# A change to a kernel

A Trainium2 kernel in raw Bass. Each change is traced through the code before it is run; then its result is given, and at the end why.

## The inputs

From the reference program:

~~~python
D_MODEL = 1024
BATCH = 1
SEQ = 512
DEPTH = 1
NSA_HEADS = 8
NSA_KV_HEADS = 2
NSA_HEAD_DIM = 64
NSA_GROUP = NSA_HEADS // NSA_KV_HEADS
NSA_WIDTH = NSA_HEADS * NSA_HEAD_DIM
CMP_BLOCK = 32
CMP_STRIDE = 16
SLC_BLOCK = 64
SLC_TOPK = 16
WINDOW = 512
Q_BLOCK = 128
FORCE_SCORE = 1e4
NEG_INF = -1e30
RWKV_HEADS = 8
RWKV_HEAD_DIM = 64
RWKV_WIDTH = RWKV_HEADS * RWKV_HEAD_DIM
DECAY_RANK = 64
ICLR_RANK = 64
VRES_RANK = 32
GATE_RANK = 128
LNX_EPS = 1e-5 * RWKV_HEAD_DIM
D_FF = 2816
CONV_WIDTH = 3
EPS = 1e-6
NSA_Q_COLS = NSA_WIDTH
NSA_KV_COLS = NSA_KV_HEADS * NSA_HEAD_DIM
NSA_GATE_COLS = NSA_HEADS * 3
RWKV_SPLITS = (RWKV_WIDTH, RWKV_WIDTH, RWKV_WIDTH, DECAY_RANK, ICLR_RANK, GATE_RANK)
RWKV_COLS = sum(RWKV_SPLITS)
MERGE_COLS = 2 * D_MODEL
IN_SPLITS = (NSA_Q_COLS, NSA_KV_COLS, NSA_KV_COLS, NSA_KV_COLS, NSA_KV_COLS, NSA_KV_COLS, NSA_KV_COLS, NSA_GATE_COLS, RWKV_COLS, MERGE_COLS)
IN_COLS = sum(IN_SPLITS)
N_ATT_GROUPS = 3
ATT_HEADS_PER_GROUP = 4
def setup_inputs(seed=0):
    out = dict(first_inputs(seed))
    for name, value in second_inputs(seed + 1).items():
        if name != "x":
            out[name + "_2"] = value
    return out
def setup_inputs(seed=0):
    import zlib
    import numpy as np
    out = dict(_drawn_inputs(seed))
    spreads = {}
    factors = {'qk_gain': 3.752,
     'rwkv_k_k': 14.975,
     'rwkv_ln_b': 3.709,
     'conv_b_2': 8.0,
     'mlstm_i_bias_2': 64.0,
     'ffn2_pre_g_2': 2.734,
     'ffn2_post_g_2': 3.935}
    for name, (base, spread) in spreads.items():
        noise = np.random.default_rng([zlib.crc32(name.encode()), seed]).standard_normal(out[name].shape)
        drawn = base * np.exp(spread * noise) if base else spread * noise
        out[name] = __import__('jax').numpy.asarray(drawn.astype(out[name].dtype))
    for name, factor in factors.items():
        out[name] = (out[name] * factor).astype(out[name].dtype)
    return out
~~~

## The kernel

This version passes the check below. Parts that the changes do not touch are left out, as marked.

~~~python
from contextlib import ExitStack
import numpy as np
import concourse.bass as bass
from concourse import mybir
F32 = mybir.dt.float32
F32R = mybir.dt.float32r
ACT = mybir.ActivationFunctionType
ALU = mybir.AluOpType
AX = mybir.AxisListType
T = 512
D = 1024
KD = D // 128
FF = 2816
KF = FF // 128
TB = T // 128
EPS = 1e-6
NEG = -1e30
NH, NG, DH = 8, 2, 64
NC = 31
A_UNITS = 11
R_TILES = 14
M_TILES = 16
LNX_EPS = 1e-5 * 64
DECAY = float(np.exp(-0.5))
STAGES = [("nsa", A_UNITS), ("rwkv_merge", R_TILES + M_TILES), ("proj", 8), ("out1", 8),
          ("up1", 2 * KF), ("down1", 24), ("up2", 2 * KF), ("down2", 24),
          ("mix", 85), ("branch", 12), ("out2", 8), ("up3", 2 * KF), ("down3", 24)]
FIRST = {}
_n = 0
for _name, _count in STAGES:
    FIRST[_name] = _n
    _n += _count
UNITS = _n
PARAMS = [("norm_mix", 8), ("norm_ffn", 8), ("mu", 14), ("w0", 4), ("a0", 4), ("k_k", 4), ("k_a", 4),
          ("r_k", 4), ("ln_w", 4), ("ln_b", 4), ("qk_gain", 4), ("ffn_conv", 3 * 2 * KF),
          ("ffn1_pre", 8), ("ffn1_post", 8), ("mix_pre", 8), ("conv_w", 64), ("conv_b", 16),
          ("head_g", 8), ("mix_post", 8), ("ffn2_pre", 8), ("ffn2_post", 8)]
COL = {}
_n = 0
for _name, _count in PARAMS:
# ... lines 41 to 46 stand in the diff
        assert per % 2 == 0
        self.at, self.turn, self.per = at, turn, per
        self.slot = at % 2
    def value(self, more=0):
        n = self.at + more
        return n if self.turn is None else self.turn * self.per + n
    def half(self):
        n = self.at // 2
        return n if self.turn is None else self.turn * (self.per // 2) + n
    def __add__(self, n):
        return Index(self.at + n, self.turn, self.per)
def build_program(nc, io):
    ctx = ExitStack()
    def sb(name, shape, dt=F32, scope=ctx):
        return scope.enter_context(nc.sbuf_tensor(name, shape, dt))
    sems = {}
    def sem(name):
        if name not in sems:
            sems[name] = ctx.enter_context(nc.semaphore(name))
        return sems[name]
    with ctx:
        raw = sb("raw", [128, 2, 1024])
        w_hi = sb("w_hi", [128, 2, 1024], F32R)
        w_lo = sb("w_lo", [128, 2, 1024], F32R)
        x = sb("x", [128, KD, T])
        h_hi = sb("h_hi", [128, KD, T], F32R)
        h_lo = sb("h_lo", [128, KD, T], F32R)
        tmp = sb("tmp", [128, 8, T])
        par = sb("par", [128, NPAR])
        ident = sb("ident", [128, 128])
        blk64 = sb("blk64", [128, 128])
        idd = sb("idd", [128, 64])
        sel = sb("sel", [128, 8])
        rst = sb("rst", [128, T])
        eps, lnx_eps = sel[:, 3:4], sel[:, 4:5]
        psum = ctx.enter_context(nc.psum_tensor("psum", [128, 8, 512], F32))
        z1 = ExitStack()
        zm = sb("zm", [128, R_TILES + M_TILES, T + 1], scope=z1)
        masks1 = sb("masks1", [128, 512 + 128 + 128 + 512 + 256], scope=z1)
        causal = masks1[:, 0:512]
        cmp_add = masks1[:, 512:640].rearrange("p (b n) -> p b n", b=TB)
        cmp_mul = masks1[:, 640:768].rearrange("p (b n) -> p b n", b=TB)
        kinds = masks1[:, 768:1536].rearrange("p (a n) -> p a n", a=6)
# ... lines 90 to 128 left out
        inv = sb("inv", [128, 2, 2, 64], scope=rw)
        dd = sb("dd", [128, 2, 2, 2, 64], scope=rw)
        de = sb("de", [128, 2, 2, 2, 64], scope=rw)
        gt = sb("gt", [128, 2, 2, 64], scope=rw)
        pt = sb("pt", [128, 2, 2, 64], scope=rw)
        ql = sb("ql", [128, 2, 2, 64], scope=rw)
        st = sb("st", [128, 8, 64], scope=rw)
        omm = sb("omm", [128, 20], scope=rw)
        rs = sb("rs", [128, 64], scope=rw)
        l_end = sb("l_end", [128, 4, 8], scope=rw)
        keep = causal
        z_k = zm[:, 4:8].rearrange("p a t -> p (a t)")
        z_rank = zm[:, 12:14].rearrange("p a t -> p (a t)")
        lora_flat = lora[:].rearrange("p a t -> p (a t)")
        sc = [t.rearrange("p (h n) -> p h n", h=2) for t in (z_k[:, 0:640], z_k[:, 640:1280], z_k[:, 1280:1920],
                                                             z_rank[:, 0:640])]
        tm = [tm_all[:, n] for n in range(4)]
        wm_pair = (wm2[:], lora_flat[:, 0:768].rearrange("p (c h n) -> p c h n", c=2, h=2))
        wm = [wm_pair[n // 2][:, n % 2] for n in range(4)]
        rw.close()
        ys = ExitStack()
        y_hi = sb("y_hi", [128, KD, T], F32R, scope=ys)
        y_lo = sb("y_lo", [128, KD, T], F32R, scope=ys)
        ys.close()
        z1.close()
        ffn = ExitStack()
        sq = sb("sq", [128, 2, T], scope=ffn)
        acc = sb("acc", [128, T], scope=ffn)
        gap = sb("gap", [128, 5, T], scope=ffn)
        hid_hi = sb("hid_hi", [128, KF, T], F32R, scope=ffn)
        hid_lo = sb("hid_lo", [128, KF, T], F32R, scope=ffn)
        ffn.close()
        z2 = ExitStack()
        gates = sb("gates", [128, 16, T], scope=z2)
        att_o = sb("att_o", [128, 4, T], scope=z2)
        mo = sb("mo", [128, KD, T], scope=z2)
        mask_t = sb("mask_t", [128, 128], scope=z2)
        ones128 = sb("ones128", [128, 128], scope=z2)
        par_if = sb("par_if", [4, 2], scope=z2)
        att = ExitStack()
        qk_st = sb("qk_st", [128, 6, T], scope=att)
        v_tm = sb("v_tm", [128, 3, TB, 129], scope=att)
# ... lines 171 to 176 stand in the diff
        att_pT = sb("att_pT", [128, 768], scope=att)
        att_small = sb("att_small", [128, 2, 4], scope=att)
        att_rcp = sb("att_rcp", [128, 1], scope=att)
        att.close()
        ml = ExitStack()
        ml_qk = sb("ml_qk", [128, 4, T], scope=ml)
        ml_v = sb("ml_v", [128, TB, 257], scope=ml)
        ml_o = sb("ml_o", [128, 2, T], scope=ml)
        ml_e = sb("ml_e", [128, 1280], scope=ml)
        ml_w = sb("ml_w", [128, 1280], scope=ml)
        ml_hn = sb("ml_hn", [128, TB, 256], scope=ml)
        ml_dg = sb("ml_dg", [128, T], scope=ml)
        ml_col = sb("ml_col", [128, 8], scope=ml)
        ml_small = sb("ml_small", [128, 16], scope=ml)
        c_row = sb("c_row", [4, T], scope=ml)
        nmu_row = sb("nmu_row", [4, T], scope=ml)
        em_row = sb("em_row", [4, T], scope=ml)
        sel4 = sb("sel4", [4, 4, T], scope=ml)
        selh = sb("selh", [4, 128], scope=ml)
        rows, b_row, zero_row = tmp[0:4, 0:4], tmp[0:4, 6], tmp[0:4, 7]
        ml.close()
        br = ExitStack()
        ah_hi = sb("ah_hi", [128, 4, T], F32R, scope=br)
        ah_lo = sb("ah_lo", [128, 4, T], F32R, scope=br)
        y2_hi = sb("y2_hi", [128, KD, T], F32R, scope=br)
        y2_lo = sb("y2_lo", [128, KD, T], F32R, scope=br)
        br.close()
        z2.close()
        block = ctx.enter_context(nc.Block())
        p0 = psum[:, 0]
        p1 = psum[:, 1]
        p2 = psum[:, 2]
        p3 = psum[:, 3]
        p4 = psum[:, 4]
        p5 = psum[:, 5]
        p6 = psum[:, 6]
        p7 = psum[:, 7]
        ML_AT = ((0, 512), (512, 896), (1024, 1280), (896, 1024))
        ml_s_ps = (psum[:, 5], psum[:, 6, 0:384], psum[:, 7, 0:256], psum[:, 6, 384:512])
        def half(n):
            return slice(64 * n, 64 * n + 64)
        def tok(n):
# ... lines 219 to 258 left out
        def _(pool):
# ... lines 260 to 269 left out
            def residual(m, ks):
                for k in ks:
                    pool.wait_ge(sem("post_scaled"), KD * m + k + 1)
                    pool.tensor_tensor(x[:, k], x[:, k], tmp[:, k], ALU.add).then_inc(sem("x_added"), 1)
# ... lines 274 to 282 left out
        def _(pe):
            def mm(out, lhsT, rhs, start=True, stop=True):
                return pe.matmul(out, lhsT, rhs, start=start, stop=stop)
# ... lines 286 to 295 left out
            def open_bank(o):
                if o.at >= 2 or o.turn is not None:
                    pe.wait_ge(sem(f"freed{o.slot}"), o.half())
# ... lines 299 to 314 left out
            def stat_of_acc(a):
                pe.wait_ge(sem("acc_done"), 9 * a + 9)
                mm(p2, ones, acc[:]).then_inc(sem("stat_sum"), 1)
            def first_unit(g, o, r, nset):
                open_unit(g)
                open_bank(o)
                for k in range(KD):
# ... lines 322 to 324 left out
                    last = mm(p2, ones, tmp[:, k], k == 0, k == KD - 1)
# ... lines 326 to 354 left out
            for n in range(4):
                for b in range(TB):
                    last = mm(p2[:, 8 * n + 2 * b:8 * n + 2 * b + 2], sq_nsa[n][:, tok(b)], sel[:, 0:2])
# ... lines 358 to 374 left out
            pe.wait_ge(sem("freed0"), 6)
# ... lines 376 to 381 left out
            for b in range(TB):
                last = pe.transpose(p2[:, tok(b)], u[:, 10, tok(b)], ident[:])
# ... lines 384 to 401 left out
            for n in range(8):
                last = pe.transpose((p2, p7)[n // 4][:, tok(n % 4)], s_cmp[:, tok(n)], ident[:])
# ... lines 404 to 444 left out
            def loop_part(t, ks):
# ... lines 446 to 448 left out
                if ks[0] == 0:
                    open_unit(w)
                    pe.wait_ge(sem(f"freed{(w + -1).slot}"), (w + -1).half() + 1)
# ... lines 452 to 488 left out
            for c in range(4):
                bank_w, bank_a, bank_g = ((p2, p3, p4), (p5, p6, p7))[c % 2]
# ... lines 491 to 499 left out
            for i in range(4):
                pe.wait_ge(sem("head_squared"), i + 2)
                for b in range(TB):
                    last = mm(p2[:, 8 * i + 2 * b:8 * i + 2 * b + 2], tmp[:, 2 * i + 1, tok(b)], sel[:, 0:2])
# ... lines 504 to 513 left out
            def turn_chunk(n):
# ... lines 515 to 517 left out
                for q, src in enumerate((a_t[:, i], tmp[:, 2 * i], dw[:, i], zm[:, 8 + i])):
                    last = pe.transpose(p2[:, tok(q)], src[:, tok(c)], ident[:])
# ... lines 520 to 534 left out
            def chunk_values(n):
# ... lines 536 to 538 left out
                for h in range(2):
                    for e in range(2):
                        last = mm(p2[half(e), half(h)], sc[k][half(e), h, 128:192], tm[k][half(e), 2, half(h)])
# ... lines 542 to 676 left out
            def pair_sums(i):
# ... lines 678 to 680 left out
                mm((p2, p4)[i % 2], blk64[:], o_rwkv[:, i]).then_inc(sem("y_mean"), 1)
# ... lines 682 to 691 left out
            def pair_spread(i):
# ... lines 693 to 697 left out
                last = spread_heads((p6, p2, p4, p6)[i], rs, 32 + 8 * i)
# ... lines 699 to 716 left out
            with pe.Fori(0, 4) as i:
                for c in range(2):
                    g = Index(FIRST["proj"] + c, i, 2)
                    open_unit(g)
                    open_bank(g)
                    pe.wait_ge(sem(f"freed_b{c}"), i)
                    for n in range(0, 8, 4):
                        bank = psum[:, g.slot] if n == 0 else psum[:, 2 + c]
                        for k in range(n, n + 4):
                            pe.wait_ge(sem("h_ready"), 8 + k + 1)
                            mm_hi(bank, g.slot, k, h_hi[:, k], h_lo[:, k], k == n)
                        open_low(g, n // 4)
                        for k in range(n, n + 4):
                            last = mm_lo(bank, g.slot, k, h_hi[:, k], k == n + 3)
                    last.then_inc(sem("unit_used"), 1)
            with pe.Fori(0, 4) as i:
                for c in range(2):
                    g = Index(FIRST["out1"] + c, i, 2)
                    unit(g, g, y_hi, y_lo, ("y_ready", 0))
            def ffn_mm(f, hset, up, down, o, stat=None):
                if stat is None:
                    first_unit(Index(FIRST[up]), Index(o), 6, hset)
                else:
                    unit(Index(FIRST[up]), Index(o), h_hi, h_lo, ("h_ready", 8 * hset))
                    stat_of_acc(stat)
                unit(Index(FIRST[up] + 1), Index(o + 1), h_hi, h_lo)
                with pe.Fori(0, KF - 1) as i:
                    for c in range(2):
                        unit(Index(FIRST[up] + 2 + c, i, 2), Index(o + 2 + c, i, 2), h_hi, h_lo)
                with pe.Fori(0, 4) as i:
                    for c in range(2):
                        for n in range(3):
                            unit(Index(FIRST[down] + 3 * c + n, i, 6), Index(o + 2 * KF + c, i, 2),
                                 hid_hi[:, 8 * n:], hid_lo[:, 8 * n:], ("hid_ready", KF * f + 8 * n),
                                 ks=range(8 if n < 2 else KF - 16),
                                 start=0 if n == 0 else -1, stop=KF - 17 if n == 2 else 99)
            ffn_mm(0, 2, "up1", "down1", 57, 0)
            ffn_mm(1, 3, "up2", "down2", 109, 1)
            stat_of_acc(2)
            first_unit(Index(FIRST["mix"]), Index(161), 4, 4)
            with pe.Fori(0, 2) as i:
                for q in range(2):
# ... lines 759 to 773 stand in the diff
                        pe.wait_ge(sem("v_tm_ready"), 3 * hh + n)
                        if n == 0:
                            pe.wait_ge(sem("att_out"), 4 * hh)
                        for b in range(TB):
                            last = pe.transpose(p3[:, tok(b)], tmp[:, 4 + n, tok(b)], ident[:])
                        last.then_inc(sem("v_tm_done"), 1)
                    def att_scores(r):
                        if r:
                            pe.wait_ge(sem("att_nb"), 4 * hh + r)
                        else:
                            pe.wait_ge(sem("roped"), 6 * hh + 6)
                        mm(p4, qk_st[:, 0, tok(r)], qk_st[:, 3])
                        for n in (1, 2):
                            last = mm(p5[:, tok(n - 1)], qk_st[:, n, tok(r)], qk_st[:, 3 + n, tok(r)])
                        last.then_inc(sem("att_scores"), 1)
                    def att_turn(r):
                        pe.wait_ge(sem("att_exp"), 4 * hh + r + 1)
                        pe.wait_ge(sem("att_pt_a"), 4 * hh + r)
                        pe.wait_ge(sem("att_pt_b"), 4 * hh + r)
                        for n in range(6):
                            last = pe.transpose((p6[:, tok(n)] if n < 4 else p7[:, tok(n - 4)]),
                                                att_p[:, r % 2, tok(n)], ident[:])
                        last.then_inc(sem("att_tm"), 1)
                    def att_pv(r):
                        pe.wait_ge(sem("att_pt_a"), 4 * hh + r + 1)
                        pe.wait_ge(sem("att_pt_b"), 4 * hh + r + 1)
                        pe.wait_ge(sem("att_normed"), 4 * hh + r)
                        for n in range(6):
                            v = v_tm[:, 0, n] if n < 4 else v_tm[:, n - 3, r]
                            last = mm(p3[:, 0:129], att_pT[:, tok(n)], v, n == 0, n == 5)
                        last.then_inc(sem("att_pv"), 1)
                    def att_back(r):
                        pe.wait_ge(sem("att_normed"), 4 * hh + r + 1)
                        pe.wait_ge(sem("att_out"), 4 * hh + r)
# ... lines 808 to 815 stand in the diff
                            att_scores(0)
                    v_blocks(2)
                    for r in range(4):
                        c, k = 9 + r // 2, 4 * (r % 2)
                        if r < 3:
                            att_scores(r + 1)
                        unit(gu + c, ou + c, h_hi, h_lo, ks=range(k, k + 2))
                        att_turn(r)
                        unit(gu + c, ou + c, h_hi, h_lo, ks=range(k + 2, k + 4))
                        if r:
                            att_back(r - 1)
                        if r == 0:
                            pe.wait_ge(sem("v_tm_ready"), 3 * hh + 3)
                        att_pv(r)
                    unit(gu + 11, ou + 11, h_hi, h_lo)
                    att_back(3)
            with pe.Fori(0, 4) as i:
                gu, ou = Index(238, i, 10), Index(206, i, 10)
                def val_blocks(n):
                    slot = n % 2
                    pe.wait_ge(sem(f"freed{slot}"), (ou + 4 + n).half() + 1)
                    for b in range(TB):
                        last = pe.transpose((p2, p3)[n][:, tok(b)], tmp[:, 4 + n, tok(b)], ident[:])
                    last.then_inc(sem("ml_v_done"), 1)
                def gate_rows():
                    pe.wait_ge(sem("row_a"), 4)
                    pe.wait_ge(sem("sel_staged"), i + 1)
                    mm(p4, selh[0:4, :], nmu_row[0:4, :])
                    for b in range(TB):
                        mm(p5[:, b:b + 1], c_row[0:4, tok(b)], selh[0:4, 0:1])
                    for b in range(TB):
                        last = mm(p5[:, 4 + b:5 + b], em_row[0:4, tok(b)], selh[0:4, 0:1])
                    last.then_inc(sem("ml_nb"), 1)
                def scores():
                    pe.wait_ge(sem("ml_q_ready"), 4 * i + 4)
                    pe.wait_ge(sem("ml_diag"), i + 1)
                    pe.wait_ge(sem("ml_out"), 2 * i)
                    for b in range(TB):
                        mm(ml_s_ps[b], ml_qk[:, 2, tok(b)], ml_qk[:, 0, 128 * b:T], True, False)
                        last = mm(ml_s_ps[b], ml_qk[:, 3, tok(b)], ml_qk[:, 1, 128 * b:T], False, True)
                    last.then_inc(sem("ml_qk_mm"), 1)
                def sums():
                    pe.wait_ge(sem("ml_w_ready"), i + 1)
# ... lines 859 to 870 left out
                for c in range(10):
                    unit(gu + c, ou + c, h_hi, h_lo)
# ... lines 873 to 904 left out
        def _(act):
# ... lines 906 to 913 left out
            def stat_root(r):
                act.wait_ge(sem("stat_sum"), r + 1)
                act.activation(p3, p2, ACT.Sqrt, bias=eps, scale=1.0 / D).then_inc(sem("stat_root"), 1)
# ... lines 917 to 936 left out
            def square_u(n, m):
                act.wait_ge(sem(f"freed{m % 2}"), m // 2 + 1)
# ... lines 939 to 957 left out
            act.activation(rq[:, 0:32], p2[:, 0:32], ACT.Sqrt, bias=eps, scale=1.0 / DH).then_inc(sem("head_root"), 1)
# ... lines 959 to 970 left out
            act.activation(gate_tm[:], p2.rearrange("p (b n) -> p b n", b=TB)[:, :, 0:24], ACT.Sigmoid)\
# ... lines 972 to 979 left out
            act.activation(pt_cmp[:, 0:512], p2, ACT.Copy).then_inc(sem("cmp_pt"), 1)
# ... lines 981 to 1025 left out
            for c in range(4):
                bank_w, bank_a = ((p2, p3), (p5, p6))[c % 2]
# ... lines 1028 to 1038 left out
            act.activation(rs[:, 0:32], p2[:, 0:32], ACT.Sqrt).then_inc(sem("head_root"), 1)
            for c in range(20, 28):
                high_part(Index(A_UNITS + c))
            def turned(n):
                k = n % 4
                act.wait_ge(sem("tr_done"), n + 1)
                act.activation(tm[k][:, 0], p2[:, 0:128], ACT.Copy, scale=-1.0)
                act.activation(wm[k][:, :, 0:64], p2[:, 128:256].rearrange("p (h k) -> p h k", h=2), ACT.Copy)
                act.activation(tm[k][:, 1:3].rearrange("p a n -> p (a n)"), p2[:, 256:512], ACT.Copy)\
# ... lines 1048 to 1101 left out
            act.wait_ge(sem("freed0"), 21)
# ... lines 1103 to 1119 left out
            def tile_hi(r, a, gains, o, i, c):
                ob = Index(o + c, i, 2)
                act.wait_ge(sem("acc_done"), 9 * a + 1 + 2 * i + c)
                wait_apart(f"freed{ob.slot}", ob.half() + 1, "x_back")
# ... lines 1124 to 1155 left out
            def ffn_act(f, up, o):
                with act.Fori(0, KF) as i:
                    gb, ub = Index(o, i, 2), Index(o + 1, i, 2)
                    if f == 0:
                        for c in range(2):
# ... lines 1161 to 1165 left out
                            if c == 0:
                                wait_apart(f"freed{ob.slot}", ob.half() + 1, "x_back")
                                act.activation(tmp[:, 2], tmp[:, 0], ACT.Silu).then_inc(sem("silu_done"), 1)
                    else:
                        act.wait_ge(sem(f"freed{gb.slot}"), gb.half() + 1)
# ... lines 1171 to 1186 left out
            act.dma_start(rope[:], io["rope"]).then_inc(sem("consts2_in"), 16)
            act.dma_start(rmat[:], io["rmat"]).then_inc(sem("consts2_in"), 16)
            act.dma_start(mask2[:], io["mask2"]).then_inc(sem("consts2_in"), 16)
            act.dma_start(mask_t[:], io["mask_t"]).then_inc(sem("consts2_in"), 16)
            act.dma_start(ones128[:], io["ones"]).then_inc(sem("consts2_in"), 16)
            act.dma_start(par_if[:], io["par_if"]).then_inc(sem("consts2_in"), 16)
            residual_hi(0, "mix_pre")
            stat_root(4)
            with act.Fori(0, 2) as i:
                for q in range(2):
                    hh = 2 * i + q
                    gu = Index(FIRST["mix"] + 11 * q + 2, i, 22)
                    def v_take(n):
                        act.wait_ge(sem("v_tm_done"), 3 * hh + n + 1)
                        act.activation(v_tm[:, n, :, 0:128], p3.rearrange("p (b d) -> p b d", b=TB), ACT.Copy)\
                            .then_inc(sem("v_tm_ready"), 1)
                    def att_exp(r):
                        act.wait_ge(sem("att_nb"), 4 * hh + r + 1)
# ... lines 1205 to 1213 left out
                    for r in range(4):
                        if r < 3:
                            att_exp(r + 1)
                        act.wait_ge(sem("att_tm"), 4 * hh + r + 1)
                        act.wait_ge(sem("att_pv"), 4 * hh + r)
# ... lines 1219 to 1221 left out
            act.wait_ge(sem("att_out"), 16)
# ... lines 1223 to 1232 left out
            with act.Fori(0, 4) as i:
                gu, ou = Index(238, i, 10), Index(206, i, 10)
                for c in range(8):
                    slot = c % 2
                    if c < 4:
# ... lines 1238 to 1241 left out
                        act.wait_ge(sem(f"freed{slot}"), (ou + c).half() + 1)
                        act.activation(ml_qk[:, c], ml_qk[:, c], ACT.Silu).then_inc(sem("ml_q_ready"), 1)
                    if c >= 6:
                        act.wait_ge(sem(f"freed{slot}"), (ou + c).half() + 1)
# ... lines 1246 to 1257 left out
                    if c in (5, 6):
                        n = c - 5
                        act.wait_ge(sem("ml_v_done"), 2 * i + n + 1)
                        act.activation(ml_v[:, :, tok(n)], (p2, p3)[n].rearrange("p (b d) -> p b d", b=TB),
# ... lines 1262 to 1303 left out
        def _(dve):
            def take(g, o, dst):
                dve.wait_ge(sem("unit_used"), g.value(1))
                dve.tensor_tensor(dst, psum[:, o.slot], rst[:], ALU.mult).then_inc(sem(f"freed{o.slot}"), 1)
# ... lines 1308 to 1342 left out
            dve.wait_ge(sem("freed0"), 3)
            dve.wait_ge(sem("freed1"), 3)
            for c in range(2):
                src = u[:, 4 + c].rearrange("p (n s) -> p s n", s=16)
                for m in range(2):
                    last = dve.tensor_tensor(
                        blocks[:, c, 16 * m:16 * m + 16, 0:NC], src[:, :, m:m + NC],
                        cmp_pe[:, c, 16 * m:16 * m + 16].unsqueeze(2).to_broadcast([128, 16, NC]), ALU.add)
# ... lines 1351 to 1398 left out
            dve.tensor_tensor(s_by_b, s_by_b, cmp_add[:, :, 0:NC].unsqueeze(2).to_broadcast([128, TB, 8, NC]), ALU.add)\
                .then_inc(sem("soft_step"), 1)
            dve.wait_ge(sem("soft_step"), 3)
            dve.tensor_reduce(cmp_nb[:], s_by_h, AX.X, ALU.max, negate=True).then_inc(sem("soft_step"), 1)
# ... lines 1403 to 1405 left out
            dve.tensor_tensor(s_by_h, s_by_h, cmp_nb[:].unsqueeze(2).to_broadcast([128, 32, NC]), ALU.add)\
# ... lines 1407 to 1409 left out
            dve.tensor_reduce(cmp_r[:], s_by_h, AX.X, ALU.add).then_inc(sem("soft_step"), 1)
# ... lines 1411 to 1427 left out
            def nsa_max(t):
# ... lines 1429 to 1434 left out
                for g in range(NG):
                    for r in range(2):
                        last = dve.tensor_tensor_reduce(out=att_s[t % 2][2 * g + r][:, 0:n],
                                                        in0=psum[:, 2 + 2 * g + r, 0:n],
                                                        in1=causal[:, 384 - 128 * b:512], scale=1.0, scalar=NEG,
                                                        op0=ALU.add, op1=ALU.max,
# ... lines 1441 to 1451 left out
            def nsa_mix(t):
# ... lines 1453 to 1459 left out
                for r in range(2):
                    for g in range(NG):
                        o = o_acc[:, b, i, g]
                        last = dve.scalar_tensor_tensor(o, sums[:, g, r, 0:DH], soft_r[:, g, r:r + 1], o,
                                                        ALU.mult, ALU.add)
# ... lines 1465 to 1474 left out
            for t in range(16):
# ... lines 1476 to 1479 left out
                if t % 4:
                    w = loop_unit(t)
                    dve.wait_ge(sem("unit_used"), w.value(1))
                    dve.tensor_tensor(zm[:, w.at - A_UNITS, 1:], p0, rst[:], ALU.mult)\
                        .then_inc(sem(f"freed{w.slot}"), 1)
                nsa_mix(t)
            dve.wait_ge(sem("nsa_out"), 16)
            dve.tensor_scalar(omm[:, 0:14], par[:, COL["mu"]:COL["mu"] + 14], -1.0, 1.0, ALU.mult, ALU.add)
            dve.tensor_scalar(omm[:, 14:18], par[:, COL["k_a"]:COL["k_a"] + 4], -1.0, 1.0, ALU.mult, ALU.add)\
# ... lines 1489 to 1494 left out
            dve.wait_ge(sem("freed0"), 14)
# ... lines 1496 to 1499 left out
            for m, n in enumerate(MIX_ORDER):
                dve.wait_ge(sem("pre_mixed"), m + 1)
                dve.scalar_tensor_tensor(zm[:, n, 0:T], zm[:, n, 0:T], col("mu", n), tmp[:, m % 8],
                                         ALU.mult, ALU.add).then_inc(sem("mixed"), 1)
# ... lines 1504 to 1514 left out
            for i in range(4):
                dve.wait_ge(sem("lora_taken"), i + 1)
                dve.tensor_tensor_scan(x[:, 4 + i], keep, dw[:, i], 0.0, ALU.mult, ALU.add)\
# ... lines 1518 to 1525 left out
            def keys_of(i):
# ... lines 1527 to 1529 left out
                dve.tensor_scalar(kh, a_t[:, i], col("k_a", i), omm[:, 14 + i:15 + i], ALU.mult, ALU.add)\
# ... lines 1531 to 1574 left out
            def values(n):
                dve.wait_ge(sem("akv_mm"), n + 1)
                dve.tensor_copy(wm[n % 4][:, :, 64:128], p2[:, 0:128].rearrange("p (h v) -> p h v", h=2))\
# ... lines 1578 to 1580 left out
            def first_power(n):
                dve.wait_ge(sem("sc_ready"), n + 2)
                for p in range(2):
                    last = dve.tensor_tensor(inv[:, p], sc[(n + p) % 4][:, :, 0:64], eye, ALU.add)
                last.then_inc(sem("inv_ready"), 1)
            def next_power(n, j):
                dve.wait_ge(sem("power_mm"), 7 * (n // 2) + (2, 3, 6, 7)[j])
                ins = dve.tensor_tensor(inv[:], inv[:], p5[:, 0:256].rearrange("p (c h n) -> p c h n", c=2, h=2),
                                        ALU.add)
                ins.then_inc(sem("inv_far" if j == 3 else "inv_ready"), 1)
            def near_applied(n):
# ... lines 1592 to 1596 left out
                dve.tensor_tensor(inv[:], de[:, :, :, 1], eyes, ALU.add).then_inc(sem("inv_ready"), 1)
# ... lines 1598 to 1603 left out
            def terms(n):
# ... lines 1605 to 1610 left out
                dve.tensor_tensor(gt[:], bank(0), by_chunk(tmp[:, 2 * i + 1, t]), ALU.add)
                dve.tensor_tensor(pt[:], bank(1), idd[:].unsqueeze(1).unsqueeze(1).to_broadcast([128, 2, 2, 64]),
                                  ALU.add)
# ... lines 1614 to 1617 left out
            def next_state(m):
                dve.wait_ge(sem("state_mm"), state_count(m))
                dve.scalar_tensor_tensor(st[:, m % 8 + 1], p0[:, 0:64], l_end[:, m // 8, m % 8:m % 8 + 1],
                                         ql[:, m // 2 % 2, m % 2], ALU.mult, ALU.add).then_inc(sem("state_ready"), 1)
            def outer_y(n):
                y = o_rwkv[:, n // 4, 128 * (n % 4):128 * (n % 4) + 256]
                dve.wait_ge(sem("y_mm"), n // 2 + 1)
                dve.tensor_tensor(y, y, p1[:, 0:256], ALU.add).then_inc(sem("y_done"), 1)
# ... lines 1626 to 1661 left out
            def center(i):
                dve.wait_ge(sem("y_mean"), i + 1)
                dve.wait_ge(sem("y_done"), 2 * i + 2)
                dve.scalar_tensor_tensor(o_rwkv[:, i], (p2, p4)[i % 2], -1.0 / DH, o_rwkv[:, i], ALU.mult, ALU.add)\
# ... lines 1666 to 1673 left out
            def normed_y(i):
# ... lines 1675 to 1677 left out
                dve.scalar_tensor_tensor(y, y, col("ln_w", i), (p6, p2, p4, p6)[i], ALU.mult, ALU.mult)\
# ... lines 1679 to 1681 left out
                dve.scalar_tensor_tensor(y, y, col("ln_b", i), zm[:, i, 0:T], ALU.add, ALU.add)\
# ... lines 1683 to 1712 left out
            with dve.Fori(0, 4) as i:
                for c in range(2):
                    g = Index(FIRST["proj"] + c, i, 2)
                    dve.wait_ge(sem("unit_used"), g.value(1))
                    dve.tensor_tensor(tmp[:, 2 * c], psum[:, g.slot], tile_of(zm, R_TILES + 2 * i + c)[:, 1:],
                                      ALU.mult).then_inc(sem(f"freed{g.slot}"), 1)
# ... lines 1719 to 1721 left out
                    dve.tensor_tensor(tmp[:, 2 * c], tmp[:, 2 * c], tmp[:, 2 * c + 1], ALU.add)\
                        .then_inc(sem("merged"), 1)
                    low_y(0, i, c)
            def add_to_x(stage, o, r, a, nset, gains, per_unit=1):
                dve.memset(acc[:], 0.0).then_inc(sem("acc_done"), 1)
                with dve.Fori(0, 4) as i:
                    for c in range(2):
# ... lines 1729 to 1732 left out
                        dve.tensor_tensor(xt, xt, psum[:, ob.slot], ALU.add).then_inc(sem(f"freed{ob.slot}"), 1)
# ... lines 1734 to 1739 left out
                        dve.tensor_tensor(acc[:], acc[:], sq[:, ob.slot], ALU.add).then_inc(sem("acc_done"), 1)
# ... lines 1741 to 1743 left out
            def ffn_dve(f, up, o):
                with dve.Fori(0, KF) as i:
                    gb, ub = Index(o, i, 2), Index(o + 1, i, 2)
                    if f == 0:
                        for c in range(2):
# ... lines 1749 to 1751 left out
                            dve.scalar_tensor_tensor(tmp[:, c, 1:], psum[:, ob.slot, 0:T - 1],
                                                     col("ffn_conv", 2 * KF + c + 2 * i), tmp[:, c, 1:],
                                                     ALU.mult, ALU.add).then_inc(sem("conv_half"), 1)
                            dve.wait_ge(sem("conv_half"), 2 * i + c + 1)
                            dve.scalar_tensor_tensor(tmp[:, c, 2:], psum[:, ob.slot, 0:T - 2],
                                                     col("ffn_conv", c + 2 * i), tmp[:, c, 2:],
                                                     ALU.mult, ALU.add).then_inc(sem(f"freed{ob.slot}"), 1)
                        dve.wait_ge(sem(f"freed{ub.slot}"), ub.half() + 1)
                    else:
                        take(Index(FIRST[up], i, 2), gb, tmp[:, 4])
                        take(Index(FIRST[up] + 1, i, 2), ub, tmp[:, 1])
                        dve.wait_ge(sem(f"freed{ub.slot}"), ub.half() + 1)
                    dve.wait_ge(sem("silu_done"), KF * f + i + 1)
                    dve.tensor_tensor(tmp[:, 3], tmp[:, 2], tmp[:, 1], ALU.mult).then_inc(sem("gated"), 1)
                    dve.wait_ge(sem("hid_rounded"), KF * f + i + 1)
                    dve.tensor_tensor(tile_of(hid_lo, i), tmp[:, 3], tile_of(hid_hi, i).bitcast(F32), ALU.subtract)\
                        .then_inc(sem("hid_ready"), 1)
            ffn_dve(0, "up1", 57)
            add_to_x("down1", 57 + 2 * KF, 2, 1, 3, "ffn1_pre", 3)
            def f_tiles(stage, o, r, a, gains, factor, per_unit):
                dve.memset(acc[:], 0.0).then_inc(sem("acc_done"), 1)
                with dve.Fori(0, 4) as i:
                    for c in range(2):
                        ob = Index(o + c, i, 2)
                        dve.wait_ge(sem("unit_used"),
                                    Index(FIRST[stage] + per_unit * (c + 1) - 1, i, 2 * per_unit).value(1))
                        dve.wait_ge(sem("squared"), 8 * r + 2 * i + c + 1)
                        dve.wait_ge(sem("acc_done"), 9 * a + 2 * i + c + 1)
                        dve.tensor_tensor(acc[:], acc[:], sq[:, ob.slot], ALU.add).then_inc(sem("acc_done"), 1)
                        dve.tensor_scalar(tile_of(tmp, 2 * i + c), psum[:, ob.slot], col(gains, 2 * i + c), factor,
                                          ALU.mult, ALU.mult).then_inc(sem(f"freed{ob.slot}"), 1)
                rms_rstd(r, p3)
                for c in range(2):
                    ob = Index(o + 6 + c)
                    dve.wait_ge(sem(f"freed{ob.slot}"), ob.half() + 1)
            def post_scale(k):
                dve.tensor_tensor(tmp[:, k], tmp[:, k], p3, ALU.mult).then_inc(sem("post_scaled"), 1)
            def residual_low(m, nset, gains):
                for k in range(KD):
                    post_scale(k)
                    if k >= 2:
                        low_x(nset, gains, k - 2)
                for k in range(KD - 2, KD):
                    low_x(nset, gains, k)
            ffn_dve(1, "up2", 109)
            f_tiles("down2", 109 + 2 * KF, 3, 2, "ffn1_post", 0.5, 3)
# ... lines 1798 to 1803 stand in the diff
                for q in range(2):
                    hh = 2 * i + q
                    gu = Index(FIRST["mix"] + 11 * q, i, 22)
# ... lines 1807 to 1820 stand in the diff
                        small = att_small[:, r % 2]
                        dve.wait_ge(sem("att_scores"), 4 * hh + r + 1)
                        dve.wait_ge(sem("att_tm"), 4 * hh + max(r - 1, 0))
                        dve.memset(small[:, 2:3], 0.0)
                        dve.tensor_tensor_reduce(out=att_p[:, r % 2, 0:512], in0=p4, in1=mask2[:, r, 0:512], scale=1.0,
                                                 scalar=NEG, op0=ALU.add, op1=ALU.max, accum_out=small[:, 0:1])
                        dve.tensor_tensor_reduce(out=att_p[:, r % 2, 512:768], in0=p5[:, 0:256],
                                                 in1=mask2[:, r, 512:768], scale=1.0, scalar=NEG, op0=ALU.add,
                                                 op1=ALU.max, accum_out=small[:, 1:2]).then_inc(sem("att_step"), 1)
                        dve.wait_ge(sem("att_step"), 8 * hh + (1, 2, 4, 6)[r])
                        dve.tensor_scalar(small[:, 3:4], small[:, 0:1], small[:, 1:2], -(128 ** -0.5),
                                          ALU.max, ALU.mult).then_inc(sem("att_nb"), 1)
                    def att_norm(r):
                        dve.wait_ge(sem("att_pv"), 4 * hh + r + 1)
                        dve.reciprocal(att_rcp[:], p3[:, 128:129]).then_inc(sem("att_step"), 1)
                        dve.wait_ge(sem("att_step"), 8 * hh + (3, 5, 7, 8)[r])
                        dve.tensor_scalar(att_on[:], p3[:, 0:128], att_rcp[:], None, ALU.mult)\
                            .then_inc(sem("att_normed"), 1)
                    def att_output(r):
                        dve.wait_ge(sem("att_back"), 4 * hh + r + 1)
                        dve.tensor_scalar(tile_of(att_o, hh)[:, r::4], p2[:, 0:128], 1.0, None, ALU.mult)\
                            .then_inc(sem("att_out"), 1)
                    for c in range(9):
                        dst = qk_st[:, c] if c < 6 else tmp[:, c - 2]
                        if c in (3, 6):
                            take(gu + c, ou + c, dst)
                        else:
                            g, o = gu + c, ou + c
                            dve.wait_ge(sem("unit_used"), g.value(1))
# ... lines 1850 to 1858 stand in the diff
                    for r in range(4):
                        if r < 3:
                            att_max(r + 1)
                        dve.wait_ge(sem("att_tm"), 4 * hh + r + 1)
                        dve.wait_ge(sem("att_pv"), 4 * hh + r)
                        dve.tensor_copy(att_pT[:, 512:768], p7[:, 0:256]).then_inc(sem("att_pt_b"), 1)
                        if r % 2:
                            c = 9 + r // 2
                            take(gu + c, ou + c, tile_of(gates, 2 * hh + r // 2))
                        if r:
                            att_output(r - 1)
                        att_norm(r)
                    att_output(3)
            dve.wait_ge(sem("unit_used"), 238)
            dve.memset(ml_v[:, :, 256:257], 1.0)
            dve.memset(zero_row, 0.0)
            dve.wait_ge(sem("sel4_in"), 16)
            dve.tensor_tensor(rows[0:4, 1], psum[32:36, 1], rst[32:36], ALU.mult).then_inc(sem("row_u"), 1)
            dve.tensor_tensor(rows[0:4, 3], psum[0:4, 1], rst[0:4], ALU.mult).then_inc(sem("freed1"), 1)
            dve.wait_ge(sem("row_u"), 1)
            dve.tensor_scalar(rows[0:4, 0], rows[0:4, 1], par_if[0:4, 1:2], None, ALU.add).then_inc(sem("row_v"), 1)
            dve.wait_ge(sem("freed1"), 103)
            dve.tensor_scalar(rows[0:4, 2], rows[0:4, 3], par_if[0:4, 0:1], None, ALU.add).then_inc(sem("row_u"), 1)
            dve.wait_ge(sem("row_a"), 3)
            dve.wait_ge(sem("row_u"), 2)
            dve.scalar_tensor_tensor(rows[0:4, 3], rows[0:4, 0], 0.0, rows[0:4, 1], ALU.min, ALU.subtract)\
                .then_inc(sem("row_v"), 1)
            dve.wait_ge(sem("row_v"), 2)
            dve.tensor_tensor_scan(b_row, rows[0:4, 3], zero_row, 0.0, ALU.add, ALU.add)\
                .then_inc(sem("row_v"), 1)
            dve.wait_ge(sem("row_v"), 3)
            dve.tensor_tensor(c_row[0:4], rows[0:4, 2], b_row, ALU.subtract).then_inc(sem("row_v"), 1)
            dve.wait_ge(sem("row_v"), 4)
            dve.tensor_tensor_scan(nmu_row[0:4], c_row[0:4], zero_row, 0.0, ALU.max, ALU.max)\
                .then_inc(sem("row_v"), 1)
            dve.wait_ge(sem("row_v"), 5)
            dve.tensor_tensor(em_row[0:4], b_row, nmu_row[0:4], ALU.add).then_inc(sem("row_v"), 1)
            dve.wait_ge(sem("row_v"), 6)
            dve.tensor_scalar(nmu_row[0:4], nmu_row[0:4], -1.0, None, ALU.mult)
            with dve.Fori(0, 4) as i:
                gu, ou = Index(238, i, 10), Index(206, i, 10)
                dve.tensor_scalar(selh[0:4], sel4[0:4, bass.ds(i, 1), 0:128].rearrange("p a t -> p (a t)"), 1.0, None,
                                  ALU.mult).then_inc(sem("sel_staged"), 1)
                for c in range(4):
                    slot = c % 2
                    t = 2 * i + (c if c < 2 else 6 + c)
                    norm_bank(gu + c, ou + c)
                    dve.wait_ge(sem("ml_scaled"), 4 * i + c + 1)
                    for n in (1, 2, 3):
                        ins = dve.scalar_tensor_tensor(ml_qk[:, c, n:], psum[:, slot, 0:T - n],
                                                       col("conv_w", t + 48 - 16 * n), ml_qk[:, c, n:],
                                                       ALU.mult, ALU.add)
# ... lines 1911 to 1913 left out
                        else:
                            ins.then_inc(sem(f"freed{slot}"), 1)
                    if c == 2:
                        dve.wait_ge(sem("ml_nb"), i + 1)
                        dve.tensor_copy(ml_col[:], p5[:, 0:8])
                        dve.tensor_tensor(ml_dg[:].rearrange("p (b t) -> p b t", b=TB),
                                          p4.rearrange("p (b t) -> p b t", b=TB),
                                          mask_t[:].unsqueeze(1).to_broadcast([128, TB, 128]), ALU.add)\
                            .then_inc(sem("ml_diag"), 1)
                for c in (4, 5):
                    take(gu + c, ou + c, tmp[:, c])
# ... lines 1925 to 1930 left out
                for c in (6, 7):
                    take(gu + c, ou + c, ml_o[:, c - 6])
# ... lines 1933 to 1937 left out
                take(gu + 8, ou + 8, tile_of(gates, 8 + 2 * i))
# ... lines 1939 to 1948 left out
                take(gu + 9, ou + 9, tile_of(gates, 9 + 2 * i))
# ... lines 1950 to 1960 left out
            with dve.Fori(0, 2) as i:
                for j in range(2):
                    for c in range(2):
# ... lines 1964 to 1967 left out
                        dve.tensor_tensor(tmp[:, 2 * c], psum[:, ob.slot], tile_of(gates, 8 + m), ALU.mult)\
                            .then_inc(sem(f"freed{ob.slot}"), 1)
# ... lines 1970 to 1972 left out
                        dve.tensor_tensor(tmp[:, 2 * c], tmp[:, 2 * c], tmp[:, 2 * c + 1], ALU.add)\
# ... lines 1974 to 1982 left out
            for k in range(KD):
                post_scale(k)
                if k % 2:
                    dve.wait_ge(sem("post_scaled"), 2 * KD + k + 1)
                    dve.tensor_tensor(x[:, k], x[:, k], tmp[:, k], ALU.add).then_inc(sem("x_final"), 1)
# ... lines 1988 to 2087 left out
def _layout2_small(a):
    f = np.float32
    half = 16
    inv = np.power(f(500000.0), -(np.arange(half, dtype=f) * f(2.0) / f(32))).astype(f)
    ang = (np.arange(T, dtype=f)[None, :] * inv[:, None]).astype(f).astype(np.float64)
    cos, sin = np.cos(ang), np.sin(ang)
    rmat = np.zeros((128, 32))
    rmat[np.arange(16) + 16, np.arange(16)] = -1
    rmat[np.arange(16), np.arange(16) + 16] = 1
# ... lines 2097 to 2105 left out
    return {"rope": np.stack([np.concatenate([cos, cos]), np.concatenate([sin, sin])], axis=1),
            "rmat": rmat, "mask2": np.concatenate([ma, mb, mc], axis=2),
            "mask_t": np.where(d <= 0, 0, NEG), "sel4": sel4, "ones": np.ones((128, 128)),
            "par_if": np.stack([a["mlstm_i_bias_2"][0], a["mlstm_f_bias_2"][0]], axis=1)}
~~~

## The check

Each version is built for the chip and then run in the instruction-level simulator with its race detector on. The run must end, and the outputs must be finite and agree with the reference within bounds. A version can fail by a data race, a semaphore race, a deadlock, NaN or inf, wrong values, a read of memory that it has not written, or a refusal by the build. The simulator fills memory that was never written with NaN and refuses most reads of bytes that still belong to an earlier tile. The race detector takes semaphore waits and drains, with what follows from them, as order. Queue order serves between TensorE's matmuls and transposes, except in the row-tile case below; on another engine it does not order a compute instruction's write after an earlier compute instruction's read, whatever the distance. It also counts as data races, when nothing orders them, two engines on one PSUM bank and 32-partition quadrant, reads included; two matmuls from different row tiles of one tiling mode into one bank and quadrant; and two Pool instructions in which different Q7 cores both read or both write the same 16 partitions, the cores being counted from each operand's start partition. A wait on an engine's compute instruction covers its earlier compute instructions. Most reads of SBUF or PSUM bytes last written under another tensor's name are refused, padding included.

## Change 1, to the kernel above

~~~diff
--- before.py
+++ after.py
@@ -41,6 +41,7 @@
     COL[_name] = _n
     _n += _count
 NPAR = _n
+SWAP = [(n + 16) % 32 for n in range(32)]
 MIX_ORDER = (12, 13, 4, 5, 6, 7, 0, 1, 2, 3, 8, 9, 10, 11)
 class Index:
     def __init__(self, at, turn=None, per=0):
@@ -171,6 +172,7 @@
         rope = sb("rope", [32, 2, T], scope=att)
         rope_t = sb("rope_t", [32, T], scope=att)
         rmat = sb("rmat", [128, 32], scope=att)
+        rope_sign = sb("rope_sign", [32, 1], scope=att)
         mask2 = sb("mask2", [128, 4, 768], scope=att)
         att_p = sb("att_p", [128, 2, 768], scope=att)
         att_on = sb("att_on", [128, 128], scope=att)
@@ -759,15 +761,6 @@
                     hh = 2 * i + q
                     gu = Index(FIRST["mix"] + 11 * q, i, 22)
                     ou = Index(161 + 11 * q, i, 22)
-                    def rotate(c):
-                        if c == 0 and q == 0:
-                            pe.wait_ge(sem("consts2_in"), 96)
-                        if c == 0:
-                            pe.wait_ge(sem("att_out"), 4 * hh)
-                        slot = (161 + 11 * q + c) % 2
-                        pe.wait_ge(sem(f"freed{slot}"), (ou + c).half() + 1)
-                        pe.wait_ge(sem("roped"), 6 * hh + c)
-                        mm(p2[0:32], rmat[:], qk_st[:, c]).then_inc(sem("rotated"), 1)
                     def v_blocks(n):
                         slot = (161 + 11 * q + 6 + n) % 2
                         pe.wait_ge(sem(f"freed{slot}"), (ou + 6 + n).half() + 1)
@@ -808,8 +801,6 @@
                         pe.transpose(p2[:, 0:128], att_on[:], ident[:]).then_inc(sem("att_back"), 1)
                     for c in range(1, 9):
                         unit(gu + c, ou + c, h_hi, h_lo)
-                        if c <= 6:
-                            rotate(c - 1)
                         if c >= 7:
                             v_blocks(c - 7)
                         if c == 7:
@@ -1798,6 +1789,12 @@
             residual_low(0, 4, "mix_pre")
             rms_rstd(4)
             dve.memset(v_tm[:, :, :, 128:129], 1.0)
+            dve.wait_ge(sem("consts2_in"), 96)
+            dve.tensor_reduce(rope_sign[:], rmat[0:32], AX.X, ALU.add).then_inc(sem("rope_signed"), 1)
+            dve.wait_ge(sem("rope_signed"), 1)
+            dve.tensor_scalar(rope[:, 1], rope[:, 1], rope_sign[:], -1.0, ALU.mult, ALU.mult)\
+                .then_inc(sem("rope_signed"), 1)
+            dve.wait_ge(sem("rope_signed"), 2)
             def by_residue(a):
                 return a.rearrange("p (m r) -> p r m", r=4)
             with dve.Fori(0, 2) as i:
@@ -1807,14 +1804,16 @@
                     ou = Index(161 + 11 * q, i, 22)
                     def rope_it(c):
                         dve.wait_ge(sem(f"freed{(ou + c).slot}"), (ou + c).half() + 1)
-                        x1, x2 = qk_st[0:32, c], p2[0:32]
-                        cos, sin, t = rope[:, 0], rope[:, 1], rope_t[:]
+                        dve.stream_shuffle(rope_t[:], qk_st[0:32, c], SWAP).then_inc(sem("rope_a"), 1)
+                        x1, t = qk_st[0:32, c], rope_t[:]
+                        cos, sin = rope[:, 0], rope[:, 1]
                         if c != 3:
-                            x1, x2, t = (a.rearrange("p (r m) -> p r m", r=4) for a in (x1, x2, t))
+                            x1, t = (a.rearrange("p (r m) -> p r m", r=4) for a in (x1, t))
                             cos, sin = by_residue(cos), by_residue(sin)
+                        dve.wait_ge(sem("rope_a"), 2 * (6 * hh + c) + 1)
                         dve.tensor_tensor(x1, x1, cos, ALU.mult)
-                        dve.tensor_tensor(t, x2, sin, ALU.mult).then_inc(sem("rope_a"), 1)
-                        dve.wait_ge(sem("rope_a"), 6 * hh + c + 1)
+                        dve.tensor_tensor(t, t, sin, ALU.mult).then_inc(sem("rope_a"), 1)
+                        dve.wait_ge(sem("rope_a"), 2 * (6 * hh + c) + 2)
                         dve.tensor_tensor(qk_st[0:32, c], qk_st[0:32, c], rope_t[:], ALU.add)\
                             .then_inc(sem("roped"), 1)
                     def att_max(r):
@@ -1850,9 +1849,6 @@
                             dve.tensor_tensor(dst.rearrange("p (r m) -> p r m", r=4), by_residue(psum[:, o.slot]),
                                               by_residue(rst[:]), ALU.mult).then_inc(sem(f"freed{o.slot}"), 1)
                         if 1 <= c <= 6:
-                            if c == 1 and q == 0:
-                                dve.wait_ge(sem("consts2_in"), 96)
-                            dve.wait_ge(sem("rotated"), 6 * hh + c)
                             rope_it(c - 1)
                         if c == 7:
                             att_max(0)
~~~

### Trace

1. Hunks in order.
 - `SWAP`: a 32-entry list, `(n + 16) % 32`.
 - `rope_sign`: a new SBUF tensor `[32, 1]` in scope `att`.
 - PE `rotate(c)` goes. With it go the PE waits on `consts2_in` 96, on `att_out` 4*hh, on `freed{slot}` and on `roped` 6*hh+c, the matmul into `p2[0:32]`, and the `rotated` increment.
 - The call `rotate(c - 1)` goes.
 - DVE prologue: a wait on `consts2_in`, a reduce of `rmat[0:32]` into `rope_sign`, and an in-place scale of `rope[:, 1]`, with the new semaphore `rope_signed`.
 - `rope_it`: `stream_shuffle` from `qk_st[0:32, c]` into `rope_t`; `rope_a` now counts two per call.
 - DVE loop: the waits on `consts2_in` and `rotated` go.

2. Is the swap with its sign the same arithmetic? `rmat[i+16, i] = -1` and `rmat[i, i+16] = 1`, so the old `out[m] = sum_k rmat[k, m] * q[k]` gave -q[m+16] for m < 16 and +q[m-16] for m >= 16. The shuffle gives q[(m+16)%32]. The mask is its own inverse, so its direction is immaterial. The row sum of `rmat` at partition p < 16 is +1, and at p >= 16 it is -1. Multiplied by -1.0 it becomes -1 and +1, and `sin` carries the right sign. Lines 2097 to 2105 are left out, but `rmat` comes from the printed lines. The values agree.

3. Prologue order. `consts2_in` gets six DMAs of 16, which is 96, so the full count covers `rope` and `rmat`. The reduce writes `rope_sign` and increments `rope_signed` to 1; DVE waits for 1 before the scalar operand is read. The VectorE page of the Trainium skill warns that a [P,1] statistic read by the next op is stale without a semaphore, and here one stands. The scale of `rope[:, 1]` brings 2, and the wait for 2 precedes the loop. This happens once, outside the Fori, so the sign is not applied twice. Closed.

4. Operand legality. All the new operands are SBUF, fp32, start partition 0, 32 partitions. `rope_sign` is a pointer scalar of [32,1] beside an immediate. The shuffle works within 32 partitions, which is one group. `rope[:, 1]` and `rope_sign` start in one quadrant. Growth is 4 bytes per partition before padding; the total cannot be formed. Nothing here is refused on the printed facts.

5. `rope_a` counts. At hh = 0, c = 0: the shuffle makes 1, wait 1; `t*sin` makes 2, wait 2. At c = 1: the shuffle makes 3, wait 2*1+1 = 3; then 4, wait 4. Middle, hh = 2, c = 3: waits 31 and 32, after 30 earlier increments. Last, hh = 3, c = 5: 2*23+1 = 47, then 48. The counts match, and all the increments are on one engine.

6. Inside one call. The shuffle reads `qk_st[0:32, c]`, and `tensor_tensor(x1, x1, cos)` writes it; the first `rope_a` wait lies between, so that write after read is ordered. `t*sin` reads `rope_t` after that same wait. The add reads both products after the second wait, which covers the earlier `x1*cos` as well. Closed.

7. Across calls: does anything order the shuffle's write of `rope_t` after the previous call's add, which reads `rope_t`? That add signals only `roped`. Formerly PE waited `roped` 6*hh+c before the rotation matmul, and DVE waited `rotated` before it wrote `rope_t` again, so the add was covered. Both links are removed.

8. First trips at hh = 0. `ou` is 161.
 - c' = 1: DVE waits `unit_used` for unit 1, writes `qk_st[:, 1]`, increments `freed0` (index 162, half 81, count 82). `rope_it(0)` waits `freed1` >= 81, then shuffle, products, and the add that reads `rope_t` and makes `roped` 1.
 - c' = 2: DVE waits `unit_used` for unit 2, writes `qk_st[:, 2]`, increments `freed1` to 82. `rope_it(1)` waits `freed0` >= (162//2)+1 = 82. That increment came from the c' = 1 take, issued before the add of `rope_it(0)`, so the wait does not cover the add.
 - Then the shuffle writes `rope_t`, and the next `rope_a` wait comes only after it.

9. Could `unit_used` for unit 2 carry the add by transitivity? PE's unit 2 opens bank index 163 with `freed1` >= 81, the take of index 161, which is earlier than the add. Between `unit(gu+1)` and `unit(gu+2)` PE now has no other wait, because `rotate` is gone and `v_blocks` begins at c = 7. The first remaining `roped` wait on PE is 6*hh+6, in `att_scores(0)` at c = 7. The weight preparation on Pool and ACT lies in left-out lines; no printed line makes it follow `roped`. The two printed uses of `roped` are the add and `att_scores`.

10. Does DVE queue order suffice? By the check, on an engine other than TensorE queue order does not order a compute instruction's write after an earlier compute instruction's read, whatever the distance. The take that lies between does not help, since nothing waits on it before the shuffle. The same pattern appears at a middle trip: for `rope_it(3)` the wait on `freed1`... more exactly index 164 has slot 0, so it is `freed0` >= 83, from the take before the add of `rope_it(2)`. At the last trip, `rope_it(5)` waits on index 166, `freed0` >= 84, again one take too early.

11. Correction of reach: between heads the pair is ordered. `rope_it(0)` of hh = 1 follows PE units that come after `att_scores(0)`, which waited `roped` 6, and DVE waited for their `unit_used`. So the fault stands within a head, five times in each.

12. Remaining removed waits. `att_out` 4*hh on PE guarded `p2`; `v_blocks(0)` still waits for it, and the next write of `p2` is `att_back(0)`, later. The `p2` read by `stat_root(4)` precedes DVE's rstd, and PE reaches `att_back` after `att_normed`, so it is ordered. `mask2` is still covered by the prologue wait. PE no longer reads `rmat`. The `qk_st` takes of the next head follow `unit_used`, which PE signals after its score matmuls.

13. Weighing: the arithmetic, counts, operands and prologue hold. The one fault is the write of `rope_t` by `stream_shuffle` in `rope_it(1)` at hh = 0, against the read of `rope_t` by the add in `rope_it(0)`; no wait covers that add. It lies in the issued program on every schedule and needs no rare timing for the detector to report it. No deadlock or semaphore fault is met before it. The forecast is a data race on `rope_t`.

Verdict before the run: it fails with a data race (chance of passing: 6 in 100).

### Result

The version failed with a data race.

~~~text
RaceCondition: Single-core race (core 0)
WRITE(rope_t) without proper synchronization with prior op READ(rope_t) which is DVE instruction #1072, but this WRITE is only synchronized with DVE instructions through #1071.
Prior Instruction I-11259 : DVE TensorTensor wait:S[rope_a]>=R[DVE_tmp_11256] out=[dt.float32@qk_st_set:[[3072, 32], [1, 512]]] in=[dt.float32@qk_st_set:[[3072, 32], [1, 512]], dt.float32@rope_t_set:[[512, 32], [1, 512]]] op=AluOpType.add  update:S[roped]++1
Current Instruction I-11267 : DVE StreamShuffle wait:S[freed0]>=R[DVE_tmp_11264] out=[dt.float32@rope_t_set:[[512, 32], [1, 512]]] in=[dt.float32@qk_st_set+512:[[3072, 32], [1, 512]]] mask=(16, 17, 18, 19, 20, 21, 22, 23, 24, 25, 26, 27, 28, 29, 30, 31, 0, 1, 2, 3, 4, 5, 6, 7, 8, 9, 10, 11, 12, 13, 14, 15)  update:S[rope_a]++1
~~~

## Trying a fix

Steps 7 and 8 found it: prior I-11259, #1072, is the add of `rope_it(0)`; current I-11267 is the shuffle of `rope_it(1)`, synchronized only through #1071. A `roped` wait for 6*hh+c before the shuffle restores the lost order within every head.

~~~diff
--- before.py
+++ after.py
@@ -1805,4 +1805,5 @@
                     def rope_it(c):
                         dve.wait_ge(sem(f"freed{(ou + c).slot}"), (ou + c).half() + 1)
+                        dve.wait_ge(sem("roped"), 6 * hh + c)
                         dve.stream_shuffle(rope_t[:], qk_st[0:32, c], SWAP).then_inc(sem("rope_a"), 1)
                         x1, t = qk_st[0:32, c], rope_t[:]
~~~

Before call c of head hh exactly 6*hh+c adds have signalled `roped`, so the wait covers the last reader of `rope_t`: 0 at the first call, 23 at the last. DVE issued those adds itself, so no deadlock arises. Later increments follow this wait, and no tensor grows. The remaining risk is a second fault in left-out lines that leaned on the removed PE waits; it looks small. Chance of passing: 90 in 100.

The patched version passed the check.

The run confirms that this one wait closes the reported pair under the check, with shuffle, sign and counts kept; the patched version was not run on a chip. It cures the fault. At c = 0 the wait adds no order: none is due at hh = 0, and step 11 shows later heads ordered.

## Why change 1 failed

The deciding rule is the stated check: off TensorE, queue order does not order a compute instruction's write after an earlier compute instruction's read, and a wait reaches no further than the instruction that raised its count. Before the change the round trip through PE, `roped` and then `rotated`, protected `rope_t`.

On a chip (not run) harm is unlikely: the VectorE queue is strict FIFO, and a 512-column take lies between.

The trace in hindsight. The forecast was right, by the real cause. Steps 7 and 8 decided it, and step 10 supplied the rule. Recounted, `rope_a` 31 and 32, 47 and 48, `freed0` 83 and 84, and five pairs per head all hold. Step 9 left Pool and ACT weight preparation to unprinted lines; the failing run settles that they carry no order from the add to the shuffle. Step 12's word on `stat_root(4)` preceding the rstd rests on the left-out body of `rms_rstd`. The patched version keeps the shuffle, sign and counts, which settles steps 2 to 5 for the simulator.

To carry over. When a cross-engine step is replaced by one on the same engine's queue, TensorE's aside, list the scratch buffers that the removed waits protected, and check that some wait or drain before each reuse reaches the last read, not merely an instruction issued ahead of it.
